# A change to a kernel

A Trainium2 kernel in Tile. Each change is traced through the code before it is run; then its result is given, and at the end why.

## The inputs

From the reference program:

~~~python
D_MODEL = 1024
BATCH = 1
SEQ = 2048
DEPTH = 1
N_MIXERS = 2
NORM_EPS = 1e-6
GLA_HEADS = 4
GLA_DK = D_MODEL // 2
GLA_DV = D_MODEL
GLA_DK_HEAD = GLA_DK // GLA_HEADS
GLA_DV_HEAD = GLA_DV // GLA_HEADS
GLA_RANK = 16
GLA_TAU = 16.0
GLA_CHUNK = 64
GLA_IN = 2 * GLA_DK + GLA_DV + GLA_RANK + GLA_DV
DSW_HEADS = 16
DSW_HEAD_DIM = D_MODEL // DSW_HEADS
DSW_WIDTH = DSW_HEADS * DSW_HEAD_DIM
DSW_GROUPS = ((128, 1), (512, 4), (2048, 16))
N_GROUPS = len(DSW_GROUPS)
DSW_IN = N_GROUPS * 3 * DSW_WIDTH + DSW_WIDTH
REL_BUCKETS = 32
REL_MAX_DIST = 2048
D_MIX = D_MODEL
M_HEADS = 4
M_DH = 96
M_W = M_HEADS * M_DH
M_CHUNK = 64
M_CONV = 4
A_HEADS = 6
A_KV = 2
A_DH = 64
A_W = A_HEADS * A_DH
A_KVW = A_KV * A_DH
WINDOW = 128
S_HEADS = 4
S_DH = 64
S_W = S_HEADS * S_DH
S_BLOCK = 128
EPS = 1e-6
SPLITS = (M_W, M_W, M_HEADS, M_HEADS, M_W,
          A_W, A_KVW, A_KVW, A_W,
          S_W, S_W, S_W, S_W)
N_IN = int(sum(SPLITS))
_drawn_inputs = setup_inputs
def setup_inputs(seed=0):
    out = dict(first_inputs(seed))
    for name, value in second_inputs(seed + 1).items():
        if name != "x":
            out[name + "_2"] = value
    return out
def setup_inputs(seed=0):
    import zlib
    import numpy as np
    out = dict(_drawn_inputs(seed))
    spreads = {}
    factors = {'g_post_2': 4.102,
     'm_conv_b_2': 6.072,
     'm_b_i_2': 64.0,
     'm_b_f_2': 24.224,
     'm_norm_g_2': 5.266,
     'm_skip_2': 8.0,
     'a_sinks_2': 25.303}
    for name, (base, spread) in spreads.items():
        noise = np.random.default_rng([zlib.crc32(name.encode()), seed]).standard_normal(out[name].shape)
        drawn = base * np.exp(spread * noise) if base else spread * noise
        out[name] = __import__('jax').numpy.asarray(drawn.astype(out[name].dtype))
    for name, factor in factors.items():
        out[name] = (out[name] * factor).astype(out[name].dtype)
    return out
~~~

## The kernel

This version passes the check below. Parts that the changes do not touch are left out, as marked.

~~~python
from contextlib import ExitStack
import numpy as np
import concourse.bass as bass
import concourse.tile as tile
from concourse import mybir
F32 = mybir.dt.float32
F32R = mybir.dt.float32r
BF16 = mybir.dt.bfloat16
U8 = mybir.dt.uint8
AF = mybir.ActivationFunctionType
OP = mybir.AluOpType
AX = mybir.AxisListType
PSUM = bass.MemoryType.PSUM
DRAM = bass.MemoryType.DRAM
S = 2048
D = 1024
T = 256
# ... lines 18 to 23 stand in the diff
        nc = self.nc
        P = self.pool
        self.cp = P("cp", 1)
        self.sp = P("stage", 2)
# ... lines 28 to 30 left out
        self.hT = [dram(f"hT{t}", [128, NK, T]) for t in range(NT)]
        self.oT = [dram(f"oT{t}", [128, NK, T]) for t in range(NT)]
        self.h2T = [dram(f"h2T{t}", [128, NK, T]) for t in range(NT)]
        self.yT = [dram(f"yT{t}", [128, NK, T]) for t in range(NT)]
# ... lines 35 to 37 left out
        self.rows = dram("rows", [2, 4, S])
# ... lines 39 to 42 left out
        self.ident = cp.tile([128, 128], F32, name="ident")
        nc.vector.tensor_scalar(self.ident, io, 0.0, None, op0=OP.is_equal)
# ... lines 45 to 51 left out
    def pool(self, name, bufs, space=None):
        kw = {} if space is None else dict(space=space)
        if space is not DRAM:
            kw["reuse_waits"] = "tile"
        return self.ctx.enter_context(self.tc.tile_pool(name=name, bufs=bufs, **kw))
    def scratch(self, ctx, name, bufs):
        return ctx.enter_context(self.tc.tile_pool(name=name, bufs=bufs, side="right", reuse_waits="tile"))
    def phase(self, ctx, name, halves=4, hf=1, pool_lo=(), **banks):
        tp = lambda n, **kw: ctx.enter_context(self.tc.tile_pool(name=n, reuse_waits="tile", **kw))
        self.banks = banks
        self.pp = tp("ps_" + name, bufs=1, space=PSUM)
        self.wp = tp("w_" + name, bufs=1)
        self.hp = tp("h_" + name, bufs=halves)
        self.hf, self.pool_lo = hf, pool_lo
        return tp("sb_" + name, bufs=2)
# ... lines 67 to 74 left out
    def act(self, out, src, func, **kw):
        i = self.nc.scalar.activation(out, src, func, **kw).ins
        self.behind(i, self.tab)
        self.acts.append(i)
    def ps(self, tag, shape):
        return self.pp.tile(shape, F32, name=tag, tag=tag, bufs=self.banks[tag])
    def split(self, hi, lo, src, eng=None):
        nc = self.nc
        nc.gpsimd.tensor_scalar(hi, src, 1.0, 0.0, op0=OP.mult, op1=OP.add)
        (eng or nc.vector).tensor_tensor(lo, src, hi.bitcast(F32), op=OP.subtract)
    def weights(self, src, name, n=256):
        nc = self.nc
        hi = self.wp.tile([128, NK, n], F32R, name=name + "h")
        lo = self.wp.tile([128, NK, n], F32R, name=name + "l")
        for j in range(0, NK, 2):
            st = self.sp.tile([128, 2, n], F32, name="stage", tag="stage")
# ... lines 91 to 96 stand in the diff
        return self.split_h(h)
    def split_h(self, h):
        nc = self.nc
        his, los = [], []
        for j in range(0, NK, 4):
            hi = self.hp.tile([128, 4, T], F32R, name="hh", tag="hh")
            lo = self.hp.tile([128, 4, T], F32R, name="hl", tag="hl")
            self.split(hi, lo, h[:, j:j + 4, :], nc.gpsimd if j in self.pool_lo else None)
# ... lines 105 to 108 left out
        mm = self.nc.tensor.matmul
# ... lines 110 to 114 left out
    def rstd(self, out, ss, n):
        nc = self.nc
        self.act(out, ss, AF.Ln, bias=self.epsc, scale=1.0 / n)
        self.act(out, out, AF.Exp, scale=-0.5)
    def silu_col(self, src, n, name):
        nc = self.nc
        e = self.cp.tile([128, n], F32, name=name)
        self.act(e, src, AF.Exp, scale=-1.0)
        self.act(e, e, AF.Ln, bias=self.onec)
        self.act(e, e, AF.Exp, scale=-1.0)
        nc.vector.tensor_tensor(e, src, e, op=OP.mult)
        return e
    def matvec(self, pool, w, c, col0, n, bufs=2):
        nc = self.nc
        acc = pool.tile([128, n], F32, name="mvacc", tag="mvacc", bufs=1)
        for k in range(NK):
            wt = pool.tile([128, n], F32, name="mvw", tag="mvw", bufs=bufs)
            nc.sync.dma_start(wt, w[k * 128:(k + 1) * 128, col0:col0 + n])
            for j in range(0, n, 512):
                if k == 0:
                    nc.vector.tensor_scalar(acc[:, j:j + 512], wt[:, j:j + 512], c[:, 0:1], None, op0=OP.mult)
                else:
                    nc.vector.scalar_tensor_tensor(acc[:, j:j + 512], wt[:, j:j + 512], c[:, k:k + 1],
                                                   acc[:, j:j + 512], op0=OP.mult, op1=OP.add)
        return acc
    def mod_cols(self, pool, w, c, bias, g, name):
        nc, cp = self.nc, self.cp
        G = cp.tile([128, NK], F32, name=name + "G")
        B = cp.tile([128, NK], F32, name=name + "B")
        pt = self.ps("tr", [128, 2 * NK])
        for half in range(2):
            acc = self.matvec(pool, w, c, half * D, D, 6)
            for j in range(NK):
                nc.tensor.matmul(pt[:, half * NK + j:half * NK + j + 1], acc[:, j * 128:(j + 1) * 128], self.onec,
                                 start=True, stop=True)
        nc.vector.tensor_tensor(B, pt[:, 0:NK], bias[:, 0:NK], op=OP.add)
        nc.vector.scalar_tensor_tensor(G, pt[:, NK:2 * NK], 1.0, bias[:, NK:2 * NK], op0=OP.add, op1=OP.add)
# ... lines 152 to 154 left out
        nc, cp, I = self.nc, self.cp, self.I
# ... lines 156 to 160 left out
    def make_h(self, h, xs, G, B):
        nc = self.nc
        for k in range(0, NK, 2):
            pt = self.ps("mm", [128, 2, T])
# ... lines 165 to 168 left out
            for kk in range(2):
                if kk == 0:
                    nc.scalar.activation(h[:, k + kk, :], pt[:, kk, :], AF.Identity,
                                         bias=B[:, k + kk:k + kk + 1], scale=G[:, k + kk:k + kk + 1])
# ... lines 173 to 176 left out
    def x_tile(self, wk, i):
# ... lines 178 to 180 left out
        sq = wk.tile([128, D], BF16, name="xsq", tag="xsq", bufs=1)
        ss = wk.tile([128, 1], F32, name="xss", tag="xss", bufs=2)
        nc.scalar.activation(sq, x, AF.Square, accum_out=ss)
# ... lines 184 to 203 left out
    def gla_pass(self, p, first):
        nc, tc, I = self.nc, self.tc, self.I
        with ExitStack() as ctx:
# ... lines 207 to 209 left out
            wq = self.weights(gw[p, 0], "wq")
            wk_ = self.weights(gw[p, 1], "wk")
# ... lines 212 to 215 left out
            for t in range(NT):
                if first:
                    h = self.hp.tile([128, NK, T], F32, name="hf", tag="hf", bufs=self.hf)
                    self.make_h(h, [self.x_tile(wk, t * 2 + i) for i in range(2)], self.G1, self.B1)
                    nc.sync.dma_start(self.hT[t], h)
                    hs = self.split_h(h)
                else:
                    hs = self.load_h(self.hT[t])
# ... lines 224 to 226 left out
    def late_mod(self, wk, j):
        nc, I = self.nc, self.I
        w, c, col = (I["ada_w"], self.ca, 2 * D + j * 512) if j < 2 else (I["mod2_w"], self.ca2, (j - 2) * 512)
        acc = self.matvec(wk, w, c, col, 512)
        if 2 <= j < 6:
            pt = self.ps("tr", [128, 4])
# ... lines 233 to 237 left out
            else:
                G = self.G2[:, i0:i0 + 4]
# ... lines 240 to 242 left out
        pt = self.ps("tr", [1, 512])
        nc.tensor.matmul(pt, self.onec, acc, start=True, stop=True)
        row = wk.tile([1, 512], F32, name="row", tag="row", bufs=1)
        src, dst = (I["gate_b1"], self.gate1) if j < 2 else (I["gate_b2"], self.gate2)
        cs = slice((j % 2) * 512, (j % 2) * 512 + 512)
        nc.sync.dma_start(row, src[0:1, cs])
        nc.vector.tensor_tensor(row, pt, row, op=OP.add)
# ... lines 250 to 254 left out
    def gla_tile(self, wk, p, t, hs, wq, wk_, wv0, wv1, wr0, wr1, ST):
        nc = self.nc
        mm = nc.tensor.matmul
# ... lines 258 to 265 left out
            pv = self.ps("mm", [128, 272])
# ... lines 267 to 269 left out
        pg = self.ps("tr", [16, T])
# ... lines 271 to 273 left out
        pa = self.ps("mm", [128, 2, T])
# ... lines 275 to 280 left out
        self.act(laf, laf, AF.Exp, scale=-1.0)
        self.act(laf, laf, AF.Ln, bias=self.onec)
# ... lines 283 to 289 left out
        self.act(E1, bm, AF.Exp, scale=1.0 / 16)
        self.act(bm, bm, AF.Exp, scale=-1.0 / 16)
# ... lines 292 to 296 left out
        self.act(dlf, dlf, AF.Exp, scale=-1.0 / 16)
        sc = 128.0 ** -0.5
        pq = self.ps("mm", [128, 2, T])
# ... lines 300 to 309 left out
        pk = self.ps("mm", [128, 2, T])
# ... lines 311 to 324 left out
            pv = self.ps("mm", [128, 256])
# ... lines 326 to 329 left out
            pr = self.ps("mm", [128, 2, 256])
# ... lines 331 to 342 left out
        pT = self.ps("tr", [128, 4, 128])
        for a in range(4):
            nc.tensor.transpose(pT[:, a, :], kS[:, a, :, :], self.ident)
        kT = wk.tile([128, 4, 128], F32, name="kT", tag="kT", bufs=1)
        nc.scalar.activation(kT, pT, AF.Copy)
        oT = wk.tile([128, 4, T], F32, name="oT", tag="oT", bufs=1)
        for i in range(2):
            po = self.ps("po", [128, 2, 256])
# ... lines 351 to 366 left out
            ss = wk.tile([128, 2], F32, name="ss", tag="ss")
# ... lines 368 to 375 left out
            pO = self.ps("tr", [128, 2, 2, 128])
# ... lines 377 to 384 left out
    def block1(self):
        nc, tc, I = self.nc, self.tc, self.I
# ... lines 387 to 391 left out
        with ExitStack() as ctx:
            self.banks = dict(tr=1)
            self.pp = ctx.enter_context(self.tc.tile_pool(name="ps_mv", bufs=1, space=PSUM, reuse_waits="tile"))
# ... lines 395 to 407 left out
    def out1_pass(self):
        nc, I = self.nc, self.I
        with ExitStack() as ctx:
            wk = self.phase(ctx, "out1", mm=4, tr=2)
            W = [self.weights(I["w_out1"][j], f"wo{j}") for j in range(4)]
# ... lines 413 to 417 left out
            for t in range(NT):
                hs = self.load_h(self.oT[t])
                xs = []
                for i in range(2):
# ... lines 422 to 425 left out
                    for half in range(2):
                        py = self.ps("mm", [128, 512])
                        for j in range(2):
                            self.dense3(py[:, j * 256:(j + 1) * 256], hs, slice(i * 128, i * 128 + 128),
                                        W[2 * half + j], slice(0, 256))
                        cs = slice(half * 512, half * 512 + 512)
                        nc.vector.tensor_tensor(xr[:, cs], py, gate[:, cs], op=OP.mult)
                        nc.gpsimd.tensor_tensor(xr[:, cs], xr[:, cs], x[:, cs], op=OP.add)
                    st = wk.tile([128, 4], F32, name="st", tag="st")
                    sq = wk.tile([128, D], BF16, name="sq", tag="sq", bufs=1)
                    nc.scalar.activation(sq, xr, AF.Square, accum_out=st[:, 0:1])
                    self.rstd(st[:, 1:2], st[:, 0:1], D)
                    nc.vector.scalar_tensor_tensor(x, xr, st[:, 1:2], fg, op0=OP.mult, op1=OP.mult)
                    nc.sync.dma_start(self.x1[r0:r0 + 128, :], x)
                    nc.scalar.activation(sq, x, AF.Square, accum_out=st[:, 2:3])
                    self.rstd(st[:, 3:4], st[:, 2:3], D)
                    xn = wk.tile([128, D], F32, name="xn", tag="xn", bufs=4)
                    nc.vector.tensor_scalar(xn, x, st[:, 3:4], None, op0=OP.mult)
                    xs.append(xn)
                if prev is not None:
                    self.put_h2(wk, t - 1, prev)
                prev = xs
            self.put_h2(wk, NT - 1, prev)
    def put_h2(self, wk, t, xs):
        h = wk.tile([128, NK, T], F32, name="h2", tag="h2", bufs=1)
        self.make_h(h, xs, self.G2, self.B2)
        self.nc.sync.dma_start(self.h2T[t], h)
    def fm(self, out, W, c0, hs):
        self.dense3(out, W, slice(c0, c0 + 128), hs, slice(0, T))
    def stack_k(self, ka, kb, pk, cols):
        nc = self.nc
        nc.scalar.activation(ka[0:64, cols], pk[0:64, :], AF.Copy)
        nc.scalar.activation(kb[64:128, cols], pk[64:128, :], AF.Copy)
        nc.vector.tensor_tensor(ka[64:128, cols], pk[0:64, :], ka[0:64, cols].bitcast(F32), op=OP.subtract)
        nc.vector.tensor_tensor(kb[0:64, cols], pk[64:128, :], kb[64:128, cols].bitcast(F32), op=OP.subtract)
    def stack_q(self, qs, pq):
        nc = self.nc
        for h in range(2):
            own, other = slice(h * 64, h * 64 + 64), slice(64 - h * 64, 128 - h * 64)
            nc.scalar.activation(qs[own, h, :], pq[own, :], AF.Copy)
            nc.scalar.activation(qs[other, h, :], pq[own, :], AF.Copy)
            nc.vector.tensor_tensor(qs[own, 2 + h, :], pq[own, :], qs[own, h, :].bitcast(F32), op=OP.subtract)
            nc.gpsimd.memset(qs[other, 2 + h, :].bitcast(F32), 0.0)
    def qk(self, out, qs, h, qt, ks):
        mm = self.nc.tensor.matmul
        mm(out, qs[:, h, qt], ks, start=True, stop=False)
        mm(out, qs[:, 2 + h, qt], ks, start=False, stop=True)
    def stick_pass(self):
        nc, I = self.nc, self.I
        mm = nc.tensor.matmul
        with ExitStack() as ctx:
            wk = self.phase(ctx, "stick", halves=3, mm=2, z=2, aT=2, po0=1, po1=1)
            self.table("sigmoid_and_others")
            wk_ = self.weights(I["c_w"][1], "sk")
            wq = self.weights(I["c_w"][0], "sq")
            wv = self.weights(I["c_wx"], "sv", 264)
            wz = self.weights(I["c_w"][2], "sz")
            kst = [wk.tile([128, S], F32R, name=f"kst{h}", tag=f"kst{h}", bufs=1) for h in range(4)]
            v = wk.tile([128, S // 128, 256], F32, name="sv", tag="sv", bufs=1)
# ... lines 485 to 518 stand in the diff
        po = self.ps(f"po{b}", [128, 128])
        carry = [None, None]
        end = (n + 1) * 128
        first = True
        while end > 0:
            w = min(512, end)
            s0 = end - w
            nb = w // 128
            aTs = []
            for h in range(2):
                pz = self.ps("z", [128, w])
                ks = kst[2 * b + h][:, s0:end]
                self.qk(pz, q, h, slice(i * 128, i * 128 + 128), ks)
                be = wk.tile([128, 512], F32, name="be", tag="be", bufs=4)
                ke = wk.tile([128, 516], F32, name="ke", tag="ke", bufs=4)
                self.act(ke[:, 0:w], pz, AF.Sigmoid, scale=-0.125)
                self.act(be[:, 0:w], pz, AF.Sigmoid, scale=0.125)
                if first:
                    for tl, fill in ((ke, 1.0), (be, 0.0)):
# ... lines 538 to 540 left out
                    nc.gpsimd.memset(ke[:, w:w + 1], 1.0)
                else:
                    nc.gpsimd.tensor_scalar(ke[:, w:w + 1], carry[h], 1.0, 0.0, op0=OP.mult, op1=OP.add)
                nc.vector.tensor_tensor_scan(ke[:, 0:w][:, ::-1], ke[:, 0:w][:, ::-1], zero.to_broadcast([128, w]),
                                             ke[:, w:w + 1], op0=OP.mult, op1=OP.add)
                eng = nc.gpsimd if self.nmul % 4 == 3 else nc.vector
                self.nmul += 1
                eng.tensor_tensor(be[:, 0:w], be[:, 0:w], ke[:, 1:w + 1], op=OP.mult)
                carry[h] = ke[:, 0:1]
                pa = self.ps("aT", [128, 4, 128])
                for j in range(nb):
                    nc.tensor.transpose(pa[:, j, :], be[:, j * 128:(j + 1) * 128], self.ident)
                aT = wk.tile([128, 4, 128], F32, name="aT", tag="aT", bufs=3)
                if h == 0:
                    nc.scalar.activation(aT[:, 0:nb, :], pa[:, 0:nb, :], AF.Copy)
                else:
                    nc.vector.tensor_copy(aT[:, 0:nb, :], pa[:, 0:nb, :])
                aTs.append(aT)
            for j in range(nb):
                for h in range(2):
                    c = (2 * b + h) * 64
                    mm(po[h * 64:h * 64 + 64, :], v[:, s0 // 128 + j, c:c + 64], aTs[h][:, j, :],
# ... lines 563 to 569 stand in the diff
        self.act(tmp, tmp, AF.Ln, bias=self.onec)
        self.act(tmp, tmp, AF.Exp, scale=-1.0)
        nc.vector.tensor_tensor(out, src, tmp, op=OP.mult)
# ... lines 573 to 579 stand in the diff
            self.bcast(sink, I["sinks"][0:1, :])
            rel = wk.tile([128, 256], F32, name="rel", tag="rel", bufs=1)
            nc.gpsimd.iota(rel, pattern=[[-1, 256]], base=128, channel_multiplier=1,
                           allow_small_or_imprecise_dtypes=True)
            bias = wk.tile([128, 3, 2, 256], F32, name="bias", tag="bias", bufs=1)
            for g in range(3):
                for kv in range(2):
                    bt = bias[:, g, kv, :]
                    nc.vector.tensor_scalar(bt, rel, -float(np.float32(2.0 ** (-8.0 * (kv * 3 + g + 1) / 6))), None,
                                            op0=OP.mult)
                    nc.gpsimd.affine_select(bt, bt, pattern=[[-1, 256]], compare_op=OP.is_ge, fill=-1e30, base=128,
# ... lines 591 to 638 stand in the diff
        lo = 128 if n == 0 else 0
        nb = 1 if n == 0 else 2
        mx = wk.tile([128, 6], F32, name="mx", tag="mx")
        den = wk.tile([128, 6], F32, name="den", tag="den")
        es = wk.tile([128, 6], F32, name="es", tag="es")
        ss = []
        for g in range(3):
            p = self.ps("sc", [128, 2, 256])
            for kv in range(2):
                ks = kst[kv][:, i * 128 + lo:i * 128 + 256]
                self.qk(p[:, kv, lo:], qs[g], kv, slice(i * 128, i * 128 + 128), ks)
            s = wk.tile([128, 2, 256], F32, name="s", tag="s", bufs=6)
            nc.vector.scalar_tensor_tensor(s[:, :, lo:], p[:, :, lo:], 0.125, bias[:, g, :, lo:],
# ... lines 652 to 657 stand in the diff
        for g in range(3):
            for kv in range(2):
                j = 2 * g + kv
                self.act(ss[g][:, kv, lo:], ss[g][:, kv, lo:], AF.Exp, bias=mx[:, j:j + 1],
                                     accum_out=den[:, j:j + 1])
        self.act(es, es, AF.Exp)
        nc.vector.tensor_tensor(den, den, es, op=OP.add)
        nc.vector.reciprocal(den, den)
# ... lines 666 to 671 stand in the diff
            for kv in range(2):
                pt = self.ps("pT", [128, 3, 128])
                for g in range(3):
                    nc.tensor.transpose(pt[:, g, :], ss[g][:, kv, sb * 128:(sb + 1) * 128], self.ident)
                pT = wk.tile([128, 3, 128], F32, name="pT", tag="pT", bufs=4)
                if kv == 0:
                    nc.scalar.activation(pT, pt, AF.Copy)
# ... lines 679 to 689 stand in the diff
        one = lambda n, s: wk.tile(s, F32, name=n, tag=n, bufs=1)
        bif = one("bif", [128, 8])
        self.bcast(bif, I["m_bif"][0:1, :])
        g = one("gate8", [128, NC, 8])
        nc.vector.tensor_tensor(g, self.gsm, bif[:, None, :].to_broadcast([128, NC, 8]), op=OP.add)
        x, e = g[:, :, 4:8], one("ge", [128, NC, 4])
        nc.scalar.activation(e, x, AF.Abs)
        self.act(e, e, AF.Exp, scale=-1.0)
        self.act(e, e, AF.Ln, bias=self.onec)
        nc.vector.scalar_tensor_tensor(x, x, 0.0, e, op0=OP.min, op1=OP.subtract)
        rm = one("rmask", [4, 4, 128])
        nc.gpsimd.memset(rm, 1.0)
        nc.gpsimd.memset(rm[:, :, 0:1], 0.0)
        mp = one("mprev", [4, NC + 1])
        nc.vector.memset(mp[:, 0:1], 0.0)
        self.mst = self.cp.tile([128, NC, 3, 4], F32, name="mst")
        self.mtmp = g, rm, mp
    def mlstm_stats(self, wk, c0):
        nc = self.nc
# ... lines 709 to 744 stand in the diff
        with ExitStack() as ctx:
            wk = self.phase(ctx, "mlstm", mm=2, qk=1, st=1, nu=1, tr=2, kv=1)
            W = [self.weights(I["e_w"][j], f"mw{j}") for j in range(4)]
            W.append(self.weights(I["e_wh"], "mw4", 128))
            one = lambda n, s: wk.tile(s, F32, name=n, tag=n, bufs=1)
            def const(key, shape):
                t = one("c_" + key, shape)
                nc.sync.dma_start(t, I[key])
                return t
# ... lines 754 to 790 stand in the diff
                    for j in range(3):
                        nc.tensor.transpose(pt[:, j, :], vf[:, j, i * 128:(i + 1) * 128], self.ident)
                    v = wk.tile([128, 4, 98], F32, name="v", tag="v", bufs=3)
                    nc.gpsimd.memset(v[:, :, 96:97], 1.0)
                    nc.vector.tensor_copy(v[:, :, 0:96], pt.rearrange("p j c -> p (j c)").rearrange(
                        "p (h e) -> p h e", h=4))
                    vs.append(v)
                qT = wk.tile([96, 4, T], F32, name="qT", tag="qT")
                kT = wk.tile([96, 4, T], F32, name="kT", tag="kT")
                for w, dst, scale in ((wk_, kT, 1.0), (wq, qT, 96.0 ** -0.5)):
                    for hp in range(2):
                        p = self.ps("qk", [96, 2, T])
                        for hh in range(2):
                            blocks = MBLK[2 * hp + hh]
                            for n, (idx, blk) in enumerate(blocks):
                                mm(p[:, hh, :], w[:, idx, :], cu[:, blk, :], start=n == 0, stop=n == len(blocks) - 1)
                        if hp == 0:
# ... lines 808 to 828 stand in the diff
        nc.gpsimd.affine_select(w, w, pattern=[[0, 4], [1, 128]], compare_op=OP.is_ge, fill=0.0, base=0,
                                channel_multiplier=-1)
        ps = self.ps("st", [128, 4, 128])
# ... lines 832 to 845 stand in the diff
                nc.tensor.transpose(pt[:, h, :], kT[:, h, tok], self.ident[0:96, 0:96])
            kw = wk.tile([128, 4, 96], F32, name="kw", tag="kw", bufs=1)
            nc.vector.tensor_tensor(kw, pt, mst[:, c, 1, :, None].to_broadcast([128, 4, 96]), op=OP.mult)
            pk = self.ps("kv", [96, 4, 97])
# ... lines 850 to 875 stand in the diff
            nc.tensor.transpose(pt[:, j, :], hf[:, j * 128:(j + 1) * 128], self.ident)
        for j in range(3):
            yj = y[:, j, tok]
# ... lines 879 to 885 stand in the diff
            wk = self.phase(ctx, "out2", mm=6)
            W = [self.weights(I["w_out2"][j], f"wp{j}") for j in range(4)]
            gg = wk.tile([128, D], F32, name="gg2", tag="gg2", bufs=1)
            self.bcast(gg, self.gate2[0:1, :])
            for t in range(NT):
                hs = self.load_h(self.yT[t])
                for i in range(2):
# ... lines 893 to 895 left out
                    st = wk.tile([128, 4], F32, name="st", tag="st")
                    sq = wk.tile([128, D], BF16, name="sq", tag="sq", bufs=1)
                    pys = []
                    for half in range(2):
                        py = self.ps("mm", [128, 512])
                        for j in range(2):
                            self.dense3(py[:, j * 256:(j + 1) * 256], hs, slice(i * 128, i * 128 + 128),
                                        W[2 * half + j], slice(0, 256))
                        nc.scalar.activation(sq[:, half * 512:half * 512 + 512], py, AF.Square,
                                             accum_out=st[:, half:half + 1])
                        pys.append(py)
                    nc.vector.tensor_tensor(st[:, 2:3], st[:, 0:1], st[:, 1:2], op=OP.add)
                    self.rstd(st[:, 3:4], st[:, 2:3], D)
                    y = wk.tile([128, D], F32, name="y", tag="y", bufs=3)
                    for half in range(2):
                        cs = slice(half * 512, half * 512 + 512)
                        nc.vector.scalar_tensor_tensor(y[:, cs], pys[half], st[:, 3:4], gg[:, cs],
                                                       op0=OP.mult, op1=OP.mult)
                        nc.gpsimd.tensor_tensor(y[:, cs], y[:, cs], x[:, cs], op=OP.add)
# ... lines 915 to 922 left out
def prep(inp):
    f = lambda a: np.ascontiguousarray(np.asarray(a))
    col = lambda a: f(np.asarray(a).reshape(-1, 128).T)
    W = {}
# ... lines 927 to 935 left out
    for p in range(2):
        h0, h1 = 2 * p, 2 * p + 1
        gw.append([units(r(h0 * 128, 256)), units(r(512 + h0 * 128, 256)),
# ... lines 939 to 969 left out
        W[key] = col(inp[name][0])
# ... lines 971 to 977 left out
        W[key] = pad
# ... lines 979 to 986 left out
def kernel(**inputs):
# ... lines 988 to 990 left out
    W = prep(inputs)
    I, arrays = {}, {}
    for key, a in W.items():
        arrays[f"in_{key}"] = a
        I[key] = nc.dram_tensor(f"in_{key}", a.shape, mybir.dt.from_np(a.dtype), kind="ExternalInput").ap()
# ... lines 996 to 1000 left out
~~~

## The check

Each version is built for the chip and then run in the instruction-level simulator with its race detector on. The run must end, and the outputs must be finite and agree with the reference within bounds. A version can fail by a data race, a semaphore race, a deadlock, NaN or inf, wrong values, a read of memory that it has not written, or a refusal by the build. The simulator fills memory that was never written with NaN and refuses most reads of bytes that still belong to an earlier tile. Tile gives a tile its slot at its first write; tiles of one tag take their slots in the order in which the code first writes them, while other ready work may be reordered; a deadlock over slots is found when the kernel is built.

## Change 1, to the kernel above

~~~diff
--- before.py
+++ after.py
@@ -18,6 +18,17 @@
 NT = S // T
 NK = D // 128
 EPS = 1e-6
+def interleave(a, na, b, nb):
+    ia = ib = 0
+    while a is not None or b is not None:
+        if b is None or (a is not None and ia * nb <= ib * na):
+            if next(a, StopIteration) is StopIteration:
+                a = None
+            ia += 1
+        else:
+            if next(b, StopIteration) is StopIteration:
+                b = None
+            ib += 1
 class K:
     def __init__(self, tc, I, O, ctx):
         self.tc, self.nc, self.I, self.O, self.ctx = tc, tc.nc, I, O, ctx
@@ -91,6 +102,19 @@
             nc.sync.dma_start(st, src[:, j:j + 2, :])
             self.split(hi[:, j:j + 2, :], lo[:, j:j + 2, :], st)
         return [hi[:, k, :] for k in range(NK)], [lo[:, k, :] for k in range(NK)]
+    def pipeline(self, src, dense, nd, mix, nm):
+        hs = self.load_h(src[0])
+        def both(t):
+            nonlocal hs
+            h = hs
+            for n, _ in enumerate(dense(t, h)):
+                if n == 1 and t + 1 < NT:
+                    hs = self.load_h(src[t + 1])
+                yield
+        for _ in both(0):
+            pass
+        for t in range(NT):
+            interleave(mix(t), nm(t), both(t + 1) if t + 1 < NT else None, nd)
     def load_h(self, src):
         h = self.hp.tile([128, NK, T], F32, name="hf", tag="hf", bufs=self.hf)
         self.nc.sync.dma_start(h, src)
@@ -485,34 +509,46 @@
             self.nmul = 0
             zero = self.cp.tile([128, 1], F32, name="zero")
             nc.vector.memset(zero, 0.0)
-            for t in range(NT):
-                hs = self.load_h(self.h2T[t])
-                qs, sz = [], wk.tile([128, 2, T], F32, name="sz", tag="sz")
+            st = {}
+            def dense(t, hs):
+                p = self.ps("mm", [128, 2, T])
                 for b in range(2):
-                    p = self.ps("mm", [128, T])
-                    self.fm(p, wk_, b * 128, hs)
-                    self.stack_k(kst[2 * b], kst[2 * b + 1], p, slice(t * T, t * T + T))
+                    self.fm(p[:, b, :], wk_, b * 128, hs)
+                    yield
                 for b in range(2):
-                    p = self.ps("mm", [128, T])
-                    self.fm(p, wq, b * 128, hs)
+                    self.stack_k(kst[2 * b], kst[2 * b + 1], p[:, b, :], slice(t * T, t * T + T))
+                p = self.ps("mm", [128, 2, T])
+                for b in range(2):
+                    self.fm(p[:, b, :], wq, b * 128, hs)
+                    yield
+                qs = []
+                for b in range(2):
                     q = wk.tile([128, 4, T], F32R, name=f"q{b}", tag=f"q{b}")
-                    self.stack_q(q, p)
+                    self.stack_q(q, p[:, b, :])
                     qs.append(q)
                 for i in range(2):
                     p = self.ps("mm", [128, 264])
                     self.dense3(p, hs, slice(i * 128, i * 128 + 128), wv, slice(0, 264))
                     nc.scalar.activation(v[:, 2 * t + i, :], p[:, 0:256], AF.Copy)
                     nc.vector.tensor_copy(self.gsm[:, 2 * t + i, :], p[:, 256:264])
+                    yield
                 pz = self.ps("mm", [128, 2, T])
                 for b in range(2):
                     self.fm(pz[:, b, :], wz, b * 128, hs)
+                    yield
+                sz = wk.tile([128, 2, T], F32, name="sz", tag="sz")
                 self.act(sz, pz, AF.Sigmoid)
                 nc.vector.tensor_tensor(sz, pz, sz, op=OP.mult)
+                st[t] = qs, sz
+            def mix(t):
+                qs, sz = st.pop(t)
                 y = wk.tile([128, 2, T], F32, name="ys", tag="ys", bufs=1)
                 for i in range(2):
-                    for b in range(2):
-                        self.stick_rows(wk, 2 * t + i, b, qs[b], i, kst, v, zero, y, sz)
+                    rows = [self.stick_rows(wk, 2 * t + i, b, qs[b], i, kst, v, zero, y, sz) for b in range(2)]
+                    for _ in zip(*rows):
+                        yield
                 nc.sync.dma_start(self.yT[t][:, 6:8, :], y)
+            self.pipeline(self.h2T, dense, 8, mix, lambda t: sum((2 * t + i) // 4 + 1 for i in range(2)))
     def stick_rows(self, wk, n, b, q, i, kst, v, zero, y, sz):
         nc = self.nc
         mm = nc.tensor.matmul
@@ -563,7 +599,10 @@
                        start=first and j == 0, stop=s0 == 0 and j == nb - 1)
             first = False
             end = s0
-        nc.vector.tensor_tensor(y[:, b, i * 128:i * 128 + 128], po, sz[:, b, i * 128:i * 128 + 128], op=OP.mult)
+            if end == 0:
+                sl = slice(i * 128, i * 128 + 128)
+                nc.vector.tensor_tensor(y[:, b, sl], po, sz[:, b, sl], op=OP.mult)
+            yield
     def silu_exp(self, out, src, tmp):
         nc = self.nc
         self.act(tmp, src, AF.Exp, scale=-1.0)
@@ -573,7 +612,7 @@
     def swa_pass(self):
         nc, I = self.nc, self.I
         with ExitStack() as ctx:
-            wk = self.phase(ctx, "swa", pool_lo=(4,), mm=2, sc=2, pT=2, po=1, tr=1)
+            wk = self.phase(ctx, "swa", pool_lo=(4,), mm=3, sc=2, pT=2, po=1)
             self.table("natural_log_exp_and_others")
             W = [self.weights(I["d_w"][j], f"aw{j}") for j in range(4)]
             sink = wk.tile([128, 6], F32, name="sink", tag="sink", bufs=1)
@@ -591,48 +630,60 @@
                                             channel_multiplier=1)
                     nc.gpsimd.affine_select(bt, bt, pattern=[[1, 256]], compare_op=OP.is_gt, fill=-1e30, base=0,
                                             channel_multiplier=-1)
-            kold, v = None, {}
-            for t in range(NT):
-                hs = self.load_h(self.h2T[t])
-                p = self.ps("mm", [128, T])
-                self.fm(p, W[1], 128, hs)
-                kst = [wk.tile([128, T + 128], F32R, name=f"akst{h}", tag=f"akst{h}") for h in range(2)]
-                self.stack_k(kst[0], kst[1], p, slice(128, T + 128))
+            kst, v, st = {}, {}, {}
+            def dense(t, hs):
+                p = self.ps("mm", [128, 2, T])
+                self.fm(p[:, 0, :], W[1], 128, hs)
+                yield
+                self.fm(p[:, 1, :], W[2], 0, hs)
+                yield
+                kst[t] = [wk.tile([128, T + 128], F32R, name=f"akst{h}", tag=f"akst{h}") for h in range(2)]
+                self.stack_k(kst[t][0], kst[t][1], p[:, 0, :], slice(128, T + 128))
                 if t:
                     for h in range(2):
-                        nc.gpsimd.tensor_scalar(kst[h][:, 0:128], kold[h][:, T:T + 128].bitcast(F32), 1.0, 0.0,
-                                                op0=OP.mult, op1=OP.add)
-                kold = kst
-                p = self.ps("mm", [128, T])
-                self.fm(p, W[2], 0, hs)
+                        nc.gpsimd.tensor_scalar(kst[t][h][:, 0:128], kst[t - 1][h][:, T:T + 128].bitcast(F32),
+                                                1.0, 0.0, op0=OP.mult, op1=OP.add)
                 vf = wk.tile([128, T], F32, name="vf", tag="vf", bufs=1)
-                nc.scalar.activation(vf, p, AF.Copy)
-                pt = self.ps("tr", [128, 2, 128])
+                nc.scalar.activation(vf, p[:, 1, :], AF.Copy)
+                qs, sz = [], wk.tile([128, 3, T], F32, name="az", tag="az")
+                p = self.ps("mm", [128, 2, T])
+                for g in range(2):
+                    self.fm(p[:, g, :], W[0], g * 128, hs)
+                    yield
+                for g in range(2):
+                    qs.append(wk.tile([128, 4, T], F32R, name=f"q{g}", tag=f"q{g}"))
+                    self.stack_q(qs[g], p[:, g, :])
+                pt = self.ps("pT", [128, 2, 128])
                 for i in range(2):
                     nc.tensor.transpose(pt[:, i, :], vf[:, i * 128:(i + 1) * 128], self.ident)
                 for i in range(2):
                     v[2 * t + i] = wk.tile([128, 128], F32, name="av", tag="av", bufs=5)
                     nc.vector.tensor_copy(v[2 * t + i], pt[:, i, :])
-                qs = []
-                for g in range(3):
-                    p = self.ps("mm", [128, T])
-                    self.fm(p, W[g // 2], (g % 2) * 128, hs)
-                    q = wk.tile([128, 4, T], F32R, name=f"q{g}", tag=f"q{g}")
-                    self.stack_q(q, p)
-                    qs.append(q)
-                sz = wk.tile([128, 3, T], F32, name="az", tag="az")
-                for g in range(3):
-                    p = self.ps("mm", [128, T])
-                    self.fm(p, W[2 + (g + 1) // 2], ((g + 1) % 2) * 128, hs)
-                    self.silu_exp(sz[:, g, :], p, sz[:, g, :])
+                p = self.ps("mm", [128, 2, T])
+                self.fm(p[:, 0, :], W[1], 0, hs)
+                yield
+                self.fm(p[:, 1, :], W[2], 128, hs)
+                yield
+                qs.append(wk.tile([128, 4, T], F32R, name="q2", tag="q2"))
+                self.stack_q(qs[2], p[:, 0, :])
+                self.silu_exp(sz[:, 0, :], p[:, 1, :], sz[:, 0, :])
+                p = self.ps("mm", [128, 2, T])
+                for g in range(2):
+                    self.fm(p[:, g, :], W[3], g * 128, hs)
+                    yield
+                self.silu_exp(sz[:, 1:3, :], p, sz[:, 1:3, :])
+                st[t] = qs, sz
+            def mix(t):
+                qs, sz = st.pop(t)
                 y = wk.tile([128, 3, T], F32, name="ya", tag="ya", bufs=1)
-                for i in range(2):
-                    self.swa_rows(wk, 2 * t + i, i, qs, kst, v, bias, sink, y, sz)
-                nc.sync.dma_start(self.yT[t][:, 3:6, :], y)
                 if t == 0:
                     self.mlstm_gates(wk)
+                for i in range(2):
+                    yield from self.swa_rows(wk, 2 * t + i, i, qs, kst[t], v, bias, sink, y, sz)
+                nc.sync.dma_start(self.yT[t][:, 3:6, :], y)
                 if 2 <= t < 6:
-                    self.mlstm_stats(wk, (t - 2) * 4)
+                    yield from self.mlstm_stats(wk, (t - 2) * 4)
+            self.pipeline(self.h2T, dense, 8, mix, lambda t: 18 + 4 * (2 <= t < 6))
     def swa_rows(self, wk, n, i, qs, kst, v, bias, sink, y, sz):
         nc = self.nc
         mm = nc.tensor.matmul
@@ -652,6 +703,7 @@
                                            op0=OP.mult, op1=OP.add)
             nc.vector.tensor_reduce(mx[:, 2 * g:2 * g + 2], s[:, :, lo:], axis=AX.X, op=OP.max)
             ss.append(s)
+            yield
         nc.vector.tensor_tensor(mx, mx, sink, op=OP.max)
         nc.vector.tensor_scalar(mx, mx, -1.0, None, op0=OP.mult)
         nc.vector.tensor_tensor(es, sink, mx, op=OP.add)
@@ -666,6 +718,7 @@
         for g in range(3):
             nc.gpsimd.tensor_tensor(ss[g][:, :, lo:], ss[g][:, :, lo:],
                                     den[:, 2 * g:2 * g + 2, None].to_broadcast([128, 2, 256 - lo]), op=OP.mult)
+        yield
         po = self.ps("po", [128, 3, 128])
         pTs = {}
         for sb in range(2 - nb, 2):
@@ -679,11 +732,13 @@
                 else:
                     nc.vector.tensor_copy(pT, pt)
                 pTs[sb, kv] = pT
+                yield
         for sb in range(2 - nb, 2):
             for kv in range(2):
                 mm(po[kv * 64:kv * 64 + 64, :, :], v[n - 1 + sb][:, kv * 64:kv * 64 + 64], pTs[sb, kv],
                    start=sb == 2 - nb, stop=sb == 1)
         nc.vector.tensor_tensor(y[:, :, i * 128:i * 128 + 128], po, sz[:, :, i * 128:i * 128 + 128], op=OP.mult)
+        yield
     def mlstm_gates(self, wk):
         nc, I = self.nc, self.I
         NC = S // 128
@@ -709,36 +764,38 @@
         one = lambda n, s: wk.tile(s, F32, name=n, tag=n, bufs=1)
         g, rm, mp = self.mtmp
         flat = lambda a: a.rearrange("p c t -> p (c t)")
-        if True:
-            li, b, m = one("liR", [4, 4, 128]), one("lfR", [4, 4, 128]), one("mR", [4, 4, 128])
-            for half, dst in ((0, li), (4, b)):
-                pt = self.ps("tr", [4, 4, 128])
-                for j in range(4):
-                    nc.tensor.transpose(pt[:, j, :], g[:, c0 + j, half:half + 4], self.ident)
-                nc.vector.tensor_copy(dst, pt)
-            nc.vector.tensor_tensor_scan(flat(m), flat(b), flat(li), mp[:, c0:c0 + 1], op0=OP.add, op1=OP.max)
-            nc.vector.tensor_copy(mp[:, c0 + 1:c0 + 5], m[:, :, 127])
-            nc.vector.tensor_tensor_scan(flat(b), flat(rm), flat(b), 0.0, op0=OP.mult, op1=OP.add)
-            pt = self.ps("tr", [128, 4, 3, 4])
-            def columns(j, src):
-                for c in range(4):
-                    nc.tensor.transpose(pt[:, c, j, :], src[:, c, :], self.ident[0:4, 0:4])
-            nc.vector.tensor_tensor(li, li, b, op=OP.subtract)
-            columns(0, li)
-            nc.vector.tensor_tensor(b, b, m, op=OP.subtract)
-            ts = slice(c0 * 128, c0 * 128 + 512)
-            nc.sync.dma_start(self.rows[0][:, ts], flat(b))
-            ws = one("wsR", [4, 4, 128])
-            nc.vector.tensor_tensor(ws, li, b[:, :, 127:128].to_broadcast([4, 4, 128]), op=OP.add)
-            self.act(ws, ws, AF.Exp)
-            columns(1, ws)
-            win = one("winR", [4, 4, 128])
-            nc.vector.tensor_tensor(win, b, mp[:, c0:c0 + 4, None].to_broadcast([4, 4, 128]), op=OP.add)
-            self.act(win, win, AF.Exp)
-            nc.sync.dma_start(self.rows[1][:, ts], flat(win))
-            self.act(m, m, AF.Exp, scale=-1.0)
-            columns(2, m)
-            nc.vector.tensor_copy(self.mst[:, c0:c0 + 4], pt)
+        li, b, m = one("liR", [4, 4, 128]), one("lfR", [4, 4, 128]), one("mR", [4, 4, 128])
+        for half, dst in ((0, li), (4, b)):
+            pt = self.ps("pT", [4, 4, 128])
+            for j in range(4):
+                nc.tensor.transpose(pt[:, j, :], g[:, c0 + j, half:half + 4], self.ident)
+            nc.vector.tensor_copy(dst, pt)
+        yield
+        nc.vector.tensor_tensor_scan(flat(m), flat(b), flat(li), mp[:, c0:c0 + 1], op0=OP.add, op1=OP.max)
+        nc.vector.tensor_copy(mp[:, c0 + 1:c0 + 5], m[:, :, 127])
+        nc.vector.tensor_tensor_scan(flat(b), flat(rm), flat(b), 0.0, op0=OP.mult, op1=OP.add)
+        pt = self.ps("pT", [128, 4, 3, 4])
+        def columns(j, src):
+            for c in range(4):
+                nc.tensor.transpose(pt[:, c, j, :], src[:, c, :], self.ident[0:4, 0:4])
+        nc.vector.tensor_tensor(li, li, b, op=OP.subtract)
+        columns(0, li)
+        nc.vector.tensor_tensor(b, b, m, op=OP.subtract)
+        ts = slice(c0 * 128, c0 * 128 + 512)
+        nc.sync.dma_start(self.rows[0][:, ts], flat(b))
+        yield
+        ws = one("wsR", [4, 4, 128])
+        nc.vector.tensor_tensor(ws, li, b[:, :, 127:128].to_broadcast([4, 4, 128]), op=OP.add)
+        self.act(ws, ws, AF.Exp)
+        columns(1, ws)
+        yield
+        win = one("winR", [4, 4, 128])
+        nc.vector.tensor_tensor(win, b, mp[:, c0:c0 + 4, None].to_broadcast([4, 4, 128]), op=OP.add)
+        self.act(win, win, AF.Exp)
+        nc.sync.dma_start(self.rows[1][:, ts], flat(win))
+        self.act(m, m, AF.Exp, scale=-1.0)
+        columns(2, m)
+        nc.vector.tensor_copy(self.mst[:, c0:c0 + 4], pt)
     def mlstm_pass(self):
         nc, I = self.nc, self.I
         mm = nc.tensor.matmul
@@ -754,37 +811,56 @@
             cw, cb = const("m_cw", [128, 3, 4]), const("m_cb", [128, 3])
             hg, sk = const("m_hg", [128, 3]), const("m_sk", [128, 3])
             wq, wk_ = const("m_wq", [128, 6, 96]), const("m_wk", [128, 6, 96])
-            ub_old = None
-            Cs = None
-            for t in range(NT):
-                hs = self.load_h(self.h2T[t])
+            st, ubs, Cs = {}, {}, [None]
+            def dense(t, hs):
                 bc = []
                 for j in range(2):
                     bc.append(wk.tile([128, 4, T], F32, name=f"bc{j}", tag=f"bc{j}", bufs=2 - j))
                     nc.sync.dma_start(bc[j], self.rows[j:j + 1, :, t * T:t * T + T].to_broadcast([128, 4, T]))
-                ub = wk.tile([128, 3, T + 3], F32, name="ub", tag="ub")
+                ub = ubs[t] = wk.tile([128, 3, T + 3], F32, name="ub", tag="ub")
                 if t == 0:
                     nc.gpsimd.memset(ub[:, :, 0:3], 0.0)
                 else:
-                    nc.gpsimd.tensor_copy(ub[:, :, 0:3], ub_old[:, :, T:T + 3])
-                ub_old = ub
+                    nc.gpsimd.tensor_copy(ub[:, :, 0:3], ubs[t - 1][:, :, T:T + 3])
                 cu = wk.tile([128, 3, T], F32, name="cu", tag="cu")
                 ca = wk.tile([128, 3, T], F32, name="ca", tag="ca", bufs=1)
-                for j in range(3):
-                    p = self.ps("mm", [128, T])
-                    self.fm(p, W[j // 2], (j % 2) * 128, hs)
-                    nc.scalar.activation(ub[:, j, 3:T + 3], p, AF.Copy)
+                vf = wk.tile([128, 3, T], F32, name="vf", tag="vf", bufs=1)
+                sz = wk.tile([128, 3, T], F32, name="mz", tag="mz")
+                def conv(j):
                     a = ca[:, j, :]
                     nc.vector.tensor_scalar(a, ub[:, j, 0:T], cw[:, j, 0:1], cb[:, j:j + 1], op0=OP.mult, op1=OP.add)
                     for k in range(1, 4):
                         nc.vector.scalar_tensor_tensor(a, ub[:, j, k:T + k], cw[:, j, k:k + 1], a,
                                                        op0=OP.mult, op1=OP.add)
+                p = self.ps("mm", [128, 2, T])
+                for j in range(2):
+                    self.fm(p[:, j, :], W[0], j * 128, hs)
+                    yield
+                nc.scalar.activation(ub[:, 0:2, 3:T + 3], p, AF.Copy)
+                conv(0)
+                conv(1)
+                p = self.ps("mm", [128, 2, T])
+                for j in range(2):
+                    self.fm(p[:, j, :], W[1], j * 128, hs)
+                    yield
+                nc.scalar.activation(ub[:, 2, 3:T + 3], p[:, 0, :], AF.Copy)
+                conv(2)
                 self.silu_exp(cu, ca, cu)
-                vf = wk.tile([128, 3, T], F32, name="vf", tag="vf", bufs=1)
-                for j in range(3):
-                    p = self.ps("mm", [128, T])
-                    self.fm(p, W[(3 + j) // 2], ((3 + j) % 2) * 128, hs)
-                    nc.scalar.activation(vf[:, j, :], p, AF.Copy)
+                nc.scalar.activation(vf[:, 0, :], p[:, 1, :], AF.Copy)
+                p = self.ps("mm", [128, 2, T])
+                for j in range(2):
+                    self.fm(p[:, j, :], W[2], j * 128, hs)
+                    yield
+                nc.scalar.activation(vf[:, 1:3, :], p, AF.Copy)
+                p = self.ps("mm", [128, 2, T])
+                for j in range(2):
+                    self.fm(p[:, j, :], W[3], j * 128, hs)
+                    yield
+                self.silu_exp(sz[:, 0:2, :], p, sz[:, 0:2, :])
+                p = self.ps("mm", [128, T])
+                self.fm(p, W[4], 0, hs)
+                self.silu_exp(sz[:, 2, :], p, sz[:, 2, :])
+                yield
                 vs = []
                 for i in range(2):
                     pt = self.ps("tr", [128, 3, 128])
@@ -808,21 +884,22 @@
                             nc.scalar.activation(dst[:, 0:2, :], p, AF.Copy, scale=scale)
                         else:
                             nc.vector.tensor_scalar(dst[:, 2:4, :], p, scale, None, op0=OP.mult)
-                sz = wk.tile([128, 3, T], F32, name="mz", tag="mz")
-                for j in range(3):
-                    p = self.ps("mm", [128, T])
-                    self.fm(p, W[(6 + j) // 2], ((6 + j) % 2) * 128, hs)
-                    self.silu_exp(sz[:, j, :], p, sz[:, j, :])
+                        yield
+                st[t] = qT, kT, vs, bc, cu, sz
+            def mix(t):
+                qT, kT, vs, bc, cu, sz = st.pop(t)
                 y = wk.tile([128, 3, T], F32, name="ym", tag="ym", bufs=1)
                 for i in range(2):
-                    Cs = self.mlstm_chunk(wk, 2 * t + i, i, qT, kT, vs[i], bc, Cs, cu, y, sz, hg, sk)
+                    yield from self.mlstm_chunk(wk, 2 * t + i, i, qT, kT, vs[i], bc, Cs, cu, y, sz, hg, sk)
                 nc.sync.dma_start(self.yT[t][:, 0:3, :], y)
+            self.pipeline(self.h2T, dense, 13, mix, lambda t: 10)
     def mlstm_chunk(self, wk, c, i, qT, kT, v, bc, Cs, cu, y, sz, hg, sk):
         nc = self.nc
         mm = nc.tensor.matmul
         tok = slice(i * 128, i * 128 + 128)
         mst = self.mst
         last = c == S // 128 - 1
+        Co = Cs[0]
         w = wk.tile([128, 4, 128], F32, name="w", tag="w")
         for h in range(4):
             self.act(w[:, h, :], bc[0][:, h, tok], AF.Exp, bias=mst[:, c, 0, h:h + 1])
@@ -832,14 +909,16 @@
         for h in range(4):
             mm(ps[:, h, :], kT[:, h, tok], qT[:, h, tok], start=True, stop=True)
         nc.vector.tensor_tensor(w, ps, w, op=OP.mult)
+        yield
         pn = self.ps("nu", [128, 4, 97])
-        if Cs is not None:
+        if Co is not None:
             qw = wk.tile([96, 4, 128], F32, name="qw", tag="qw", bufs=1)
             nc.gpsimd.tensor_tensor(qw, qT[:, :, tok], bc[1][0:96, :, tok], op=OP.mult)
         for h in range(4):
-            mm(pn[:, h, :], w[:, h, :], v[:, h, 0:97], start=True, stop=Cs is None)
-            if Cs is not None:
-                mm(pn[:, h, :], qw[:, h, :], Cs[:, h, :], start=False, stop=True)
+            mm(pn[:, h, :], w[:, h, :], v[:, h, 0:97], start=True, stop=Co is None)
+            if Co is not None:
+                mm(pn[:, h, :], qw[:, h, :], Co[:, h, :], start=False, stop=True)
+        yield
         if not last:
             pt = self.ps("tr", [128, 4, 96])
             for h in range(4):
@@ -850,26 +929,26 @@
             for h in range(4):
                 mm(pk[:, h, :], kw[:, h, :], v[:, h, 0:97], start=True, stop=True)
             Cn = wk.tile([96, 4, 97], F32, name="Cn", tag="Cn")
-            if Cs is None:
+            if Co is None:
                 nc.vector.tensor_copy(Cn, pk)
             else:
-                nc.gpsimd.tensor_tensor(Cn, Cs, bc[1][0:96, :, i * 128 + 127:i * 128 + 128].to_broadcast([96, 4, 97]),
+                nc.gpsimd.tensor_tensor(Cn, Co, bc[1][0:96, :, i * 128 + 127:i * 128 + 128].to_broadcast([96, 4, 97]),
                                         op=OP.mult)
                 nc.vector.tensor_tensor(Cn, pk, Cn, op=OP.add)
-        else:
-            Cn = None
-        sm = wk.tile([128, 4, 4], F32, name="sm", tag="sm")
-        r, ss, d, hn = sm[:, 0, :], sm[:, 1, :], sm[:, 2, :], wk.tile([128, 4, 96], F32, name="hn", tag="hn")
-        for h in range(4):
-            nc.scalar.activation(hn[:, h, :], pn[:, h, 0:96], AF.Square, accum_out=ss[:, h:h + 1])
+            Cs[0] = Cn
+            yield
+        sm = wk.tile([128, 2, 4], F32, name="sm", tag="sm")
+        d, ss, hn = sm[:, 0, :], sm[:, 1, :], wk.tile([128, 4, 96], F32, name="hn", tag="hn", bufs=1)
+        sq = wk.tile([128, 96], BF16, name="sq", tag="sq", bufs=1)
         nc.scalar.activation(d, pn[:, :, 96], AF.Abs)
         nc.vector.tensor_tensor(d, d, mst[:, c, 2, :], op=OP.max)
-        nc.vector.reciprocal(r, d)
-        nc.vector.tensor_tensor(d, r, r, op=OP.mult)
-        nc.vector.tensor_tensor(ss, ss, d, op=OP.mult)
+        nc.vector.reciprocal(d, d)
+        nc.vector.tensor_tensor(hn, pn[:, :, 0:96], d[:, :, None].to_broadcast([128, 4, 96]), op=OP.mult)
+        for h in range(4):
+            nc.scalar.activation(sq, hn[:, h, :], AF.Square, accum_out=ss[:, h:h + 1])
         self.rstd(ss, ss, 96)
-        nc.vector.tensor_tensor(r, r, ss, op=OP.mult)
-        nc.vector.tensor_tensor(hn, pn[:, :, 0:96], r[:, :, None].to_broadcast([128, 4, 96]), op=OP.mult)
+        nc.gpsimd.tensor_tensor(hn, hn, ss[:, :, None].to_broadcast([128, 4, 96]), op=OP.mult)
+        yield
         pt = self.ps("tr", [128, 3, 128])
         hf = hn.rearrange("p h e -> p (h e)")
         for j in range(3):
@@ -879,7 +958,7 @@
             nc.scalar.activation(yj, cu[:, j, tok], AF.Copy, scale=sk[:, j:j + 1])
             nc.vector.scalar_tensor_tensor(yj, pt[:, j, :], hg[:, j:j + 1], yj, op0=OP.mult, op1=OP.add)
         nc.gpsimd.tensor_tensor(y[:, :, tok], y[:, :, tok], sz[:, :, tok], op=OP.mult)
-        return Cn
+        yield
     def out2_pass(self):
         nc, I = self.nc, self.I
         with ExitStack() as ctx:
~~~

### Trace

1. Hunks in order.
 - `interleave` is new: it advances two generators in proportion to their counts. It holds no tiles.
 - `pipeline` is new: `both(t)` drives `dense(t)` and, after its second yield, calls `load_h(src[t + 1])`. `mix(t)` is mixed with `both(t + 1)`. This touches tags `hf`, `hh`, `hl`.
 - `stick_pass` is split into `dense` and `mix`. The K and q `mm` tiles become `[128, 2, T]`, and the two `stick_rows` generators are stepped together by `zip`. Tags touched: `q{b}`, `sz`, `ys`, `be`, `ke`, `aT`, `z`, `po0`, `po1`.
 - `stick_rows` moves the final product under `if end == 0` and yields once per block.
 - `swa_pass` has `mm=3` and no `tr`; transposes use `pT`. Tags: `akst`, `av`, `q0..q2`, `az`, `vf`.
 - `swa_rows` and `mlstm_stats` gain yields; the `tr` tiles become `pT`.
 - `mlstm_pass` is split alike. `mlstm_chunk` keeps its state in `Cs[0]`, normalises `hn` before squaring, and `hn` gets `bufs=1`.

2. `interleave` and the hand-over. Could `mix(t + 1)` pop `st` before it is set? The loop runs while either generator is alive, so `dense(t + 1)` runs past its last yield to `st[t] = qs, sz` before the loop ends. For t=0, `for _ in both(0)` exhausts it. For t=7 the third argument is None and the `b is None` branch runs only `a`. No gap.

3. `load_h` in the middle of `dense`. In stick, `halves=3`, and one `hs` takes two `hh` and two `hl` tiles. The load for t+1 is written after the K products of t, while the q, v and z products still read the old `hh`. The new first half takes the third slot; the new second half waits for the old first half. Do the old readers depend on the new tile? The remaining products of `dense(t)` read old halves, weights and `mm` tiles only, so other ready work can pass the waiting split and release the slot. No cycle is visible there.

4. PSUM counts. Stick: mm 2 + z 2 + aT 2 + po0 1 + po1 1 = 8 banks. Swa: 3 + 2 + 2 + 1 = 8. Mlstm keeps 2 + 1 + 1 + 1 + 2 + 1 = 8. A `[128, 2, 256]` F32 tile is 2048 bytes, one bank as the Trainium skill's page on PSUM gives it. Two groups share that bank, one after the other; the second group's start clears bits but not data, and the first is finished by then, if `dense3` (its body left out) closes its group in the call. `po0` and `po1` are separate banks, so interleaving b=0 with b=1 cannot clear the other's bits.

5. `zip(*rows)`. Both generators have the same n, so equal trip counts. After the last pair, `zip` resumes `rows[0]`, which ends, and `rows[1]` is not resumed. Is anything lost? The product into `y` stands before the last yield, so both halves are written.

6. `ke` and the carry under interleaving. The printed line is `ke = wk.tile([128, 516], F32, name="ke", tag="ke", bufs=4)`. One step of one generator makes two `ke` tiles (h=0, 1) and keeps `carry[h] = ke[:, 0:1]`. Next block, the code writes first `self.act(ke[:, 0:w], pz, AF.Sigmoid, scale=-0.125)` and then `nc.gpsimd.tensor_scalar(ke[:, w:w + 1], carry[h], ...)`.
 Before the change, one row ran alone: block 0 made tiles 0, 1; block 1 made 2, 3, reading 0, 1. Tile 4 reused slot 0 after its last reader, which wrote tile 2.

7. The same by hand after the change. For t=0, 1 (n=0..3), `end` is at most 512, so one trip, no carry is read, and every `ke` dies within its step. For t=2, i=0, n=4: `end` = 640; trip one has w=512, s0=128; trip two has w=128, s0=0. `zip` gives trip one of b=0 (call its tiles A0, A1), then trip one of b=1 (B0, B1), then trip two of b=0.
 A0, A1, B0, B1 fill the four slots, whatever the starting slot. The fifth tile, A0', needs the slot of A0. Its first write is the Sigmoid, which must wait until A0 is released, hence for every reader of A0. One of those readers is the `tensor_scalar` reading `carry[0]`, which is A0's column 0, and its output is `ke[:, w:w + 1]` of A0'. That instruction cannot go before A0' has a slot. So A0' waits for A0's release, and A0's release waits for a write into A0'.

8. Could reordering break the loop? If the gpsimd copy were placed before the Sigmoid, it would be the first write of A0' and still need the slot of the tile it reads. Could B's tiles free a slot instead? B0 is read by b=1's trip two, written later; tiles of one tag take slots in code order, and A0' comes before B0'. No hunk alters `bufs=4` for `ke`. The cycle stays on every schedule, and it recurs for all n from 4 to 15.

9. `be`, `aT`. Each `be` is last read by its transposes in the same step, and `aT` (3 slots) by the `po` products of the same step, so neither carries across a yield.

10. Swa slots. While `mix(t)` reads v[2t-1], v[2t], v[2t+1], `dense(t + 1)` makes v[2t+2], v[2t+3]: five, matching `bufs=5`. `akst` for t+1 takes the pair of t-1, last read in `mix(t - 1)` and `dense(t)`. The stats `pt` stays open over two yields, but dense makes one `pT` per t, which fits the other bank.

11. Mlstm slots. `bc1` has one slot: its t+1 load waits for `mix(t)`, which needs nothing of it. The third `v` slot takes v[2t+2], and v[2t+3] waits for chunk 2t only. New Pool operands `hn` and `ss` are in SBUF, so the no-PSUM rule for GpSimd in the Trainium skill's PSUM page is met. The `sq` output is written but not read.

12. Weighing. The later passes show no fault in the printed lines, and operand legality looks sound. The `ke` ring needs more live tiles than four once two rows alternate with a carry, and the cycle is certain from n=4. Slot deadlocks are found when the kernel is built, so this is met before any value or race could be seen. The forecast is a deadlock over the `ke` slots in the stick pass.

Verdict before the run: it deadlocks (chance of passing: 3 in 100).

### Result

The version deadlocked.

~~~text
DeadlockException: Deadlock detected!
Tile stage_15965 (needed by I-15966, InstDMACopy from kernel.py::102) is waiting for a slot of tag 'stage' (without tag= or offset=, a tile's tag is its name) of pool 'stage' (bufs=2); all of that tag's slots are held by stage_15957, stage_15961.
Tile ke_11782 (needed by I-11785, InstTensorScalarPtr from kernel.py::579) is waiting for a slot of tag 'ke' (without tag= or offset=, a tile's tag is its name) of pool 'sb_stick' (bufs=4); all of that tag's slots are held by ke_11622, ke_11643, ke_11673, ke_11694.
Tile z_11809 (needed by I-11810, InstMatmult from kernel.py::495) is waiting for a slot of tag 'z' (without tag= or offset=, a tile's tag is its name) of pool 'ps_stick' (bufs=2); all of that tag's slots are held by z_11778, z_11792.
Tile q0_12593 (needed by I-12597, InstMemset from kernel.py::492) is waiting for a slot of tag 'q0' (without tag= or offset=, a tile's tag is its name) of pool 'sb_stick' (bufs=2); all of that tag's slots are held by q0_11491, q0_11999.
Tile q1_12602 (needed by I-12606, InstMemset from kernel.py::492) is waiting for a slot of tag 'q1' (without tag= or offset=, a tile's tag is its name) of pool 'sb_stick' (bufs=2); all of that tag's slots are held by q1_11500, q1_12008.
Tile mm_12907 (needed by I-12908, InstMatmult from kernel.py::136) is waiting for a slot of tag 'mm' (without tag= or offset=, a tile's tag is its name) of pool 'ps_stick' (bufs=2); all of that tag's slots are held by mm_12442, mm_12751.
Tile sz_12801 (needed by I-12802, InstActivation from kernel.py::87) is waiting for a slot of tag 'sz' (without tag= or offset=, a tile's tag is its name) of pool 'sb_stick' (bufs=2); all of that tag's slots are held by sz_11613, sz_12191.
Tile hf_13702 (needed by I-13703, InstDMACopy from kernel.py::120) is waiting for a slot of tag 'hf' (without tag= or offset=, a tile's tag is its name) of pool 'h_stick' (bufs=1); all of that tag's slots are held by hf_12956.
[cut]
~~~

## Trying a fix

Step 7 found this fault. The message's `ke_11782` is its A0'; `ke_11622` and `ke_11643` are A0 and A1, `ke_11673` and `ke_11694` are B0 and B1, holding all of `bufs=4`. A fifth slot lets the carry copy run and free A0.

~~~diff
--- before.py
+++ after.py
@@ -567,5 +567,5 @@
                 self.qk(pz, q, h, slice(i * 128, i * 128 + 128), ks)
                 be = wk.tile([128, 512], F32, name="be", tag="be", bufs=4)
-                ke = wk.tile([128, 516], F32, name="ke", tag="ke", bufs=4)
+                ke = wk.tile([128, 516], F32, name="ke", tag="ke", bufs=5)
                 self.act(ke[:, 0:w], pz, AF.Sigmoid, scale=-0.125)
                 self.act(be[:, 0:w], pz, AF.Sigmoid, scale=0.125)
~~~

At most four `ke` tiles carry into a step. A0' takes the fifth slot, its copy frees A0 for A1', whose copy frees A1 for B0', and so on each trip. The cost is 2080 bytes per partition; the printed tiles of the stick pass come to about 195 KiB with it, under the usable 208 KiB, with left-out constants beside them. A later pass could still hide a second fault, but its counted slots close no cycle. Chance of passing: 85 in 100.

The patched version passed the check.

The run confirms that five `ke` slots let the build finish, that no wait on another tag hides behind the first, and that the outputs agree; the patched version was not run on a chip. The patch cures the fault and keeps the whole change. It gives up one more `ke` slot of SBUF. With one spare slot, A1' still waits for the copy out of A0.

## Why change 1 failed

The rule, from the check's description, the message and the code: a tile waits for a slot until a holder's last access, read or write, has run, so a tag stops when each holder's last access is by an instruction that writes, or must otherwise wait for, a tile still waiting for that tag.

The carry line and `bufs=4` also stand in the passing kernel. There one row ran alone: two carried tiles plus two new ones, four in all.

On a chip. The build stops while the instructions are being ordered, so no program exists and nothing reaches a chip.

The trace in hindsight. The forecast was right. Steps 6 to 8 decided it, and the message agrees with them. It gives the copy as the instruction in need, the order that step 8 covers. Step 7 speaks of A0's slot and step 8 of B's; A1 was left unsaid but is held likewise by `carry[1]`. Step 4 rested on `dense3`, whose body is left out. The patched version passed with the later passes unchanged, so neither the build nor the simulator met a fault in the `akst`, `av`, `pT`, `bc` and `v` slots of steps 10 and 11.

To carry over. When generators that ran one after another are interleaved, count for each tag the tiles whose views are carried across a yield, summed over the generators alive, and compare with `bufs` less the tiles the next step must write before it frees one.
